# A change to a kernel

A Trainium2 kernel in Tile. Each change is traced through the code before it is run; then its result is given, and at the end why.

## The inputs

From the reference program:

~~~python
D_MODEL = 1024
BATCH = 1
SEQ = 512
DEPTH = 1
D_RNN = 1024
RNN_BLOCKS = 4
RNN_BW = D_RNN // RNN_BLOCKS
CONV_W = 4
LRU_C = 8.0
ATT_GROUPS = ((128, 1), (512, 4), (2048, 16))
N_GROUPS = len(ATT_GROUPS)
ATT_HEADS = 8
ATT_HEAD_DIM = 64
ATT_W = ATT_HEADS * ATT_HEAD_DIM
ATT_BLOCK = 128
OFF_XR = 0
OFF_YR = OFF_XR + D_RNN
OFF_Q = OFF_YR + D_RNN
OFF_K = OFF_Q + N_GROUPS * ATT_W
OFF_V = OFF_K + N_GROUPS * ATT_W
OFF_GA = OFF_V + N_GROUPS * ATT_W
OFF_GB = OFF_GA + D_MODEL
N_IN = OFF_GB + D_MODEL
N_EXPERTS = 32
TOP_K = 4
D_FF = D_MODEL
SWIGLU_ALPHA = 1.702
SWIGLU_LIMIT = 7.0
MOE_BLOCK = 128
PLE_DIM = 256
ALPHA = (2.0 * DEPTH) ** 0.25
BETA = (8.0 * DEPTH) ** -0.25
LN_EPS = 1e-5
kernel_name = 'hybrid_rglru_dilated_attn_moe_deepnorm'
_first_inputs = setup_inputs
_narrow_inputs = setup_inputs
~~~

The reference program's inputs, by name, type and shape:

~~~text
x: float32 [1, 512, 1024]
p: float32 [1, 1, 512, 256]
w_in: float32 [1, 1024, 8704]
conv_w: float32 [1, 4, 1024]
conv_b: float32 [1, 1024]
w_rg: float32 [1, 4, 256, 256]
b_rg: float32 [1, 1024]
w_ig: float32 [1, 4, 256, 256]
b_ig: float32 [1, 1024]
lru_lambda: float32 [1, 1024]
w_rnn_out: float32 [1, 1024, 1024]
w_att_out: float32 [1, 512, 1024]
w_out: float32 [1, 1024, 1024]
ln1_g: float32 [1, 1024]
ln1_b: float32 [1, 1024]
w_router: float32 [1, 1024, 32]
b_router: float32 [1, 32]
w_gate: float32 [1, 32, 1024, 1024]
b_gate: float32 [1, 32, 1024]
w_up: float32 [1, 32, 1024, 1024]
b_up: float32 [1, 32, 1024]
w_down: float32 [1, 32, 1024, 1024]
b_down: float32 [1, 32, 1024]
ln2_g: float32 [1, 1024]
ln2_b: float32 [1, 1024]
w_ple: float32 [1, 256, 1024]
w_ple_gate: float32 [1, 1024, 1024]
b_ple_gate: float32 [1, 1024]
ln3_g: float32 [1, 1024]
ln3_b: float32 [1, 1024]
~~~

## The kernel

This version passes the check below. Parts that the changes do not touch are left out, as marked.

~~~python
import math
from collections import deque
from contextlib import ExitStack
import concourse.bass as bass
import concourse.tile as tile
from concourse import mybir
from concourse.masks import make_identity
F32 = mybir.dt.float32
F32R = mybir.dt.float32r
BF16 = mybir.dt.bfloat16
I32 = mybir.dt.int32
U32 = mybir.dt.uint32
AF = mybir.ActivationFunctionType
OP = mybir.AluOpType
AX = mybir.AxisListType
PSUM = bass.MemoryType.PSUM
S = 512
D = 1024
KT = D // 128
R = 4
HEADS = 8
NG = 3
AW = 512
OFF_XR, OFF_YR, OFF_Q, OFF_K, OFF_V, OFF_GA, OFF_GB = 0, 1024, 2048, 3584, 5120, 6656, 7680
E = 32
TOP = 4
PLE = 256
SM = 64
ALPHA = 2.0 ** 0.25
EPS = 1e-5
NEG = -1e30
class InOrder:
    def __init__(self, tc, engine):
        self.tc, self.engine, self.on = tc, engine, False
    def __getattr__(self, name):
        method = getattr(self.engine, name)
        def call(*args, **kw):
            ins = method(*args, **kw)
            return self.tc.keep_in_program_order(ins) if self.on else ins
        return call
class TwoBanks:
    def __init__(self, tiles):
        self.tiles = tiles
    def __getitem__(self, key):
        return self.tiles[key[1].start // 512]
def build(tc, a, out):
    nc = tc.nc
    V, A, T = [InOrder(tc, engine) for engine in (nc.vector, nc.scalar, nc.tensor)]
    G = nc.gpsimd
    w_in = a["w_in"][0]
    def hi_lo(hi, lo, src):
        A.activation(hi, src, AF.Copy)
        V.tensor_tensor(lo, src, hi.bitcast(F32), op=OP.subtract)
    def mm3(ps, lhs, rhs, first, last):
        T.matmul(ps, lhs[0], rhs[0], start=first, stop=False)
        T.matmul(ps, lhs[0], rhs[1], start=False, stop=False)
        T.matmul(ps, lhs[1], rhs[0], start=False, stop=last)
    stacks = []
    def stack():
        stacks.append(ExitStack())
        return stacks[-1]
    top = stack()
    const = top.enter_context(tc.tile_pool(name="const", bufs=1))
    ident = const.tile([128, 128], F32, name="ident")
    make_identity(nc, ident)
    dram = top.enter_context(tc.tile_pool(name="dram", bufs=1, space=bass.MemoryType.DRAM))
    tab = dram.tile([S, D], F32, name="tab")
    gtab = dram.tile([S, E], F32, name="gtab")
    ytok = dram.tile([S * TOP, D], F32, name="ytok")
    stab = dram.tile([E // 2 * (128 + SM), 1], I32, name="stab")
    pled = dram.tile([S, D], F32, name="pled")
    phase1 = stack()
    wp = phase1.enter_context(tc.tile_pool(name="w", bufs=2))
    def w_load(parts, kt=KT):
        n = sum(p.shape[1] for p in parts)
        raw = wp.tile([128, kt, n], F32, name="wraw", bufs=2)
        c = 0
        for p in parts:
            m = p.shape[1]
            nc.sync.dma_start(raw[:, :, c:c + m], p.rearrange("(k p) n -> p k n", p=128))
            c += m
        return raw
    def w_split(raw, into=None):
        _, kt, n = raw.shape
        if into is None:
            into = [wp.tile([128, kt, n], F32R, name=name) for name in ("whi", "wlo")]
        hi, lo = into
        for k in range(0, kt, 4):
            c = slice(k, min(k + 4, kt))
            hi_lo(hi[:, c], lo[:, c], raw[:, c])
        return hi, lo
    def w_unit(parts, kt=KT, into=None):
        return w_split(w_load(parts, kt), into)
    def run_units(units):
        ws = [w_unit(*units[0][:2])]
        for n, (_, _, use) in enumerate(units):
            if n + 1 < len(units):
                ws.append(w_unit(*units[n + 1][:2]))
            use(ws[n])
    bgu = const.tile([128, D], F32R, name="bgu")
    bdn = const.tile([128, D], F32R, name="bdn")
    xt_st = stack()
    xtp = xt_st.enter_context(tc.tile_pool(name="xt", bufs=1))
    xth = xtp.tile([128, KT, S], F32R, name="xth")
    xtl = xtp.tile([128, KT, S], F32R, name="xtl")
    x_v = a["x"][0].rearrange("(r i) d -> i r d", r=R)
    out_v = out[0].rearrange("(r i) d -> i r d", r=R)
    def project(ps, w, m, ks=range(KT)):
        c = slice(m * 128, m * 128 + 128)
        for k in ks:
            mm3(ps, (w[0][:, k, c], w[1][:, k, c]), (xth[:, k], xtl[:, k]), k == 0, k == KT - 1)
    o_st = stack()
    op_ = o_st.enter_context(tc.tile_pool(name="o", bufs=1))
    def o_tile(p, dt=F32):
        return op_.tile([128, S], dt, name=f"o{p}", tag=f"o{p}")
    def gh_tile(n, dt=F32):
        return op_.tile([128, 2, S], dt, name=f"gh{n}", tag=f"gh{n}")
    ot = [o_tile(p) for p in range(4)]
    att = stack()
    ap_ = att.enter_context(tc.tile_pool(name="att", bufs=2))
    mk = att.enter_context(tc.tile_pool(name="mask", bufs=1))
    dr = att.enter_context(tc.tile_pool(name="attd", bufs=2, space=bass.MemoryType.DRAM))
    ps_p = att.enter_context(tc.tile_pool(name="psp", bufs=2, space=PSUM))
    ps_s = att.enter_context(tc.tile_pool(name="pss", bufs=2, space=PSUM))
    ps_t = att.enter_context(tc.tile_pool(name="pst", bufs=2, space=PSUM))
    ps_o = att.enter_context(tc.tile_pool(name="pso", bufs=1, space=PSUM))
    mask0 = mk.tile([128, 256], F32, name="mask0")
    mask12 = mk.tile([128, 2, 128], F32, name="mask12")
    with tc.tile_pool(name="mtmp", bufs=1) as mt:
        di = mt.tile([128, 256], I32, name="di")
        G.iota(di, pattern=[[-1, 256]], base=128, channel_multiplier=1)
        df = mt.tile([128, 256], F32, name="df")
        V.tensor_copy(df, di)
        d4 = mt.tile([128, 128], I32, name="d4")
        V.tensor_scalar(d4, di[:, 128:], 3, None, op0=OP.bitwise_and)
        d4f = mt.tile([128, 128], F32, name="d4f")
        V.tensor_copy(d4f, d4)
        t0 = mt.tile([128, 256], F32, name="t0")
# ... lines 139 to 144 left out
    def blk(n):
        return slice(n * 128, n * 128 + 128)
    def cls(r):
        return slice(r, S, R)
    def qkv_items(p, st):
        def cols(off, g, n=128):
            return w_in[:, off + g * AW + p * 128: off + g * AW + p * 128 + n]
        def to_q(g, ps):
            A.activation(st["q"][:, g], ps, AF.Copy)
        def to_k(g, ps):
            A.activation(st["k"][0:64, g, 0], ps[0:64], AF.Copy)
            V.tensor_copy(st["k"][64:128, g, 1], ps[64:128])
        def qk_item(n, ps=None):
            if n == 0:
                st["q"] = ap_.tile([128, NG, S], F32, name="q")
                st["k"] = ap_.tile([128, NG, 2, S], F32, name="k")
# ... lines 161 to 164 left out
            if ps is None:
                if n % 2 == 0:
                    st["w"] = w_unit([cols(off, g) for off, g, _ in todo[n:n + 2]])
                ps = ps_p.tile([128, S], F32, name="pp")
                project(ps, st["w"], n % (st["w"][0].shape[2] // 128))
            todo[n][2](todo[n][1], ps)
        def v0_item(n):
            if n == 0:
                st["w"] = w_unit([cols(OFF_V, 0, 256)])
                st["v0"] = ap_.tile([128, R, 256], F32, name="v0")
            ps = ps_p.tile([128, 2, 256], F32, name="pp")
            for j in range(2):
                c = blk(n + j)
                for k in range(KT):
                    mm3(ps[:, j], (xth[:, k, c], xtl[:, k, c]), (st["w"][0][:, k], st["w"][1][:, k]),
                        k == 0, k == KT - 1)
            A.activation(st["v0"][:, n:n + 2], ps, AF.Copy)
        def v12_item(classes):
            if classes[0] == 0:
                st["w12"] = [w_unit([cols(OFF_V, g, 256)[half * 512:half * 512 + 512] for g in (1, 2)], 4)
                             for half in range(2)]
                st["v12"] = ap_.tile([128, R, 512], F32, name="v12")
            pss = [ps_p.tile([128, 512], F32, name="pp") for _ in classes]
# ... lines 188 to 200 left out
    def gate_items():
        w = []
        def item(c):
            if c % 2 == 0:
                w.append(w_unit([w_in[:, OFF_YR + c * 128:OFF_YR + c * 128 + 256]]))
            ps = ps_p.tile([128, S], F32, name="pp")
            project(ps, w[-1], c % 2)
            A.activation(gh[c // 2][:, c % 2], ps, AF.Gelu_apprx_tanh)
        return [lambda c=c: item(c) for c in range(KT)]
    def att_a(p, n, st):
        if n == 0:
            st["st"] = ap_.tile([128, 2, R, 4], F32, name="st")
            st["u"] = ap_.tile([128, 2, R, 2, 64], F32, name="u")
# ... lines 214 to 216 left out
        s0 = ps_s.tile([128, 2, 256], F32, name="s")
# ... lines 218 to 220 left out
        s12 = ps_s.tile([128, 2, 256], F32, name="s")
# ... lines 222 to 224 left out
        nm = ap_.tile([128, 2, 2], F32, name="nm")
        for side, (s, mask, c) in enumerate(((s0, mask0, lo), (s12, mask12.rearrange("p a b -> p (a b)"), 0))):
            m = ap_.tile([128, 2, 256], F32, name=f"sm{side}")
# ... lines 228 to 235 left out
        if n == R - 1:
            t = st["other"] = ap_.tile([128, 2, R, 4], F32, name="other")
            d = [dr.tile([S, 4], F32, name=f"d{side}") for side in range(2)]
# ... lines 239 to 244 left out
    def att_b(n, sm):
        pts = []
        for side in range(2):
            bs = range(2) if n or side else (1,)
            tp = ps_t.tile([128, 2, 2, 128], F32, name="pt")
# ... lines 250 to 252 left out
            pt = ap_.tile([128, 2, 2, 128], F32, name=f"pt{side}")
# ... lines 254 to 260 left out
    def att_c(p, n, st, pts):
        o = ps_o.tile([128, 2, 2, 64], F32, name="o")
        v0, v12 = [sts[p - p % 2][key] for key in ("v0", "v12")]
        for h in range(2):
            c = p % 2 * 128 + h * 64
            for b in range(2) if n else (1,):
                T.matmul(o[:, 0, h], pts[0][:, h, b], v0[:, n - 1 + b, c:c + 64], start=b == 0 or n == 0, stop=b == 1)
        for h in range(2):
            for g in range(2):
                c = g * 256 + p % 2 * 128 + h * 64
                T.matmul(o[:, 1, h], pts[1][:, h, g], v12[:, n, c:c + 64], start=g == 0, stop=g == 1)
        A.activation(st["u"][:, :, n], o, AF.Copy)
    def att_d(p, st):
        own, other = st["st"], st["other"]
        top_ = ap_.tile([128, 2, R, 2], F32, name="top")
        V.tensor_tensor(top_, own[..., 0:2], other[..., 0:2], op=OP.max)
        e = ap_.tile([128, 2, 2, R, 2], F32, name="e")
        z = ap_.tile([128, 2, R, 2], F32, name="z")
# ... lines 279 to 288 left out
        oT = ps_o.tile([128, S], F32, name="oT")
# ... lines 290 to 306 left out
    for q in range(4):
        for kk in range(2):
            k = 2 * q + kk
            tp = ps_t.tile([128, S], F32, name="pt")
# ... lines 311 to 313 left out
        if q == 0:
            w = w_split(raw[0])
            ps = ps_p.tile([128, S], F32, name="pp")
# ... lines 317 to 348 left out
    mgp = mg_st.enter_context(tc.tile_pool(name="mg", bufs=1, side="right"))
    def mg_tile(j, c, dt=F32):
        return mgp.tile([128, S], dt, name=f"mg{j}_{c}", tag=f"mg{j}_{c}")
# ... lines 352 to 354 left out
    fp = mid.enter_context(tc.tile_pool(name="mid", bufs=2))
    oth = fp.tile([128, 4, S], F32R, name="oth", bufs=1)
    ghh = fp.tile([128, KT, S], F32R, name="ghh", bufs=1)
    otl, ghl = [], []
    mid_ps = stack()
    ps_p = mid_ps.enter_context(tc.tile_pool(name="psp", bufs=4, space=PSUM))
    ps_g = mid_ps.enter_context(tc.tile_pool(name="psg", bufs=4, space=PSUM))
    rnn = stack()
    r1 = rnn.enter_context(tc.tile_pool(name="rnn1", bufs=1))
    rp = rnn.enter_context(tc.tile_pool(name="rnn", bufs=2))
    pr = r1.tile([64, 128], F32, name="pr")
# ... lines 366 to 368 left out
    tp = ps_g.tile([128, 64], F32, name="pg")
    T.transpose(tp, pr, ident[:64, :64])
    par = r1.tile([128, 8, 8], F32, name="par")
    V.tensor_copy(par.rearrange("p j c -> p (j c)"), tp)
    lam = par[:, 7]
    sp = {n: r1.tile([128, 8], F32, name="sp_" + n) for n in ("z", "d", "w", "w2", "s", "m", "c", "c4")}
# ... lines 375 to 390 left out
    def rnn_in(n, w):
        xc[n] = rp.tile([128, 2, S], F32, name="xc")
        xcs[n] = [rp.tile([128, 2, S], F32R, name=name, bufs=1) for name in ("xch", "xcl")]
        for m in range(2):
            c = 2 * n + m
            ps = ps_p.tile([128, S], F32, name="pp")
            project(ps, w, m)
            xr = rp.tile([128, S + 3], F32, name="xr")
# ... lines 399 to 405 left out
    def rnn_out(n, w):
        r, g, q = [rp.tile([128, 2, S], F32, name="t_" + k, bufs=1) for k in "rgq"]
        for j, (t, row) in enumerate(((g, 6), (r, 5))):
            for m in range(2):
                c = slice(j * 256 + m * 128, j * 256 + m * 128 + 128)
                ps = ps_g.tile([128, S], F32, name="pg")
# ... lines 412 to 434 left out
    def gate(j, u, w):
        for m in range(2):
            ps = ps_p.tile([128, S], F32, name="pp")
            project(ps, w, m)
            A.activation(gates[j][2 * u + m], ps, AF.Sigmoid)
    def cols(w, u):
        return [w[:, u * 256:u * 256 + 256]]
# ... lines 442 to 452 left out
    bt = bt_st.enter_context(tc.tile_pool(name="bt", bufs=1))
    braw = bt.tile([128, 2, D], F32, name="braw")
# ... lines 455 to 467 left out
    lor = bt.tile([128, D], F32R, name="lor")
# ... lines 469 to 473 left out
    zero = bt.tile([128, D], F32, name="zero")
# ... lines 475 to 477 left out
    none = bt.tile([128, stab.shape[0] // 128], I32, name="none")
    G.memset(none, S * TOP)
    G.dma_start(stab.rearrange("(p n) o -> p (n o)", p=128), none)
    def branch(w, u, src, g, after):
        kt = len(src[1])
        for m in range(2):
            c = slice(m * 128, m * 128 + 128)
            ps = ps_p.tile([128, S], F32, name="pp")
            for k in range(kt):
                mm3(ps, (w[0][:, k, c], w[1][:, k, c]), (src[0][:, k], src[1][k]), k == 0, k == kt - 1)
            V.tensor_tensor(g[2 * u + m], g[2 * u + m], ps, op=OP.mult)
            after(2 * u + m)
    def merge(c):
        g = fp.tile([128, S], F32, name="g")
        V.tensor_tensor(g, gates[0][c], gates[1][c], op=OP.add)
        mgh[c], mgl[c] = [mg_tile(j, c, F32R) for j in range(2)]
        hi_lo(mgh[c], mgl[c], g)
    units = []
    for u in range(4):
# ... lines 497 to 506 left out
    w3 = ring.enter_context(tc.tile_pool(name="w3", bufs=1))
    wr_p = ring.enter_context(tc.tile_pool(name="ring", bufs=2))
    mo = stack()
    mp = mo.enter_context(tc.tile_pool(name="moe1", bufs=1))
    slots = {"wraw": (wp, 2), "ring": (wr_p, 4), "ringb": (wr_p, 2)}
    order = deque(["ring"] * 4 + ["ring2"] * 2 + ["wraw"] * 2)
    w_n = [0]
    def w_pair(shape):
        w_n[0] += 1
        pool = w3 if w_n[0] % 3 == 0 else wp
        return [pool.tile(shape, F32R, name=name) for name in ("whi", "wlo")]
    def slot(tag, shape, dt=F32):
        pool, m = slots[tag]
        return pool.tile(shape, dt, name=tag, tag=tag, bufs=m)
    def next_slot(shape):
        order.rotate(-1)
        return slot(order[-1], shape)
    mats, regs = {}, {}
    srcs = {"g": a["w_gate"][0], "u": a["w_up"][0], "d": a["w_down"][0]}
    loads = deque([(0, "g"), (0, "u")])
    for e in range(E):
        loads += [(e + 1, "g"), (e, "d"), (e + 1, "u")] if e < E - 2 else []
    loads += [(E - 1, "g"), (E - 1, "u"), (E - 2, "d")]
    loads = deque((e, k, q) for e, k in loads for q in range(4))
    perm = mp.tile([1, E], I32, name="perm")
    def load_next(n=4):
        for _ in range(min(n, len(loads))):
            e, k, q = loads.popleft()
            t = next_slot([128, 2, D])
            if e and e not in regs:
                regs[e] = nc.values_load(perm[0:1, e:e + 1], engines=[mybir.EngineType.SP], min_val=0, max_val=E - 1,
                                         skip_runtime_bounds_check_because="a permutation of the experts")
            src = srcs[k][bass.ds(regs[e], 1)].rearrange("o (p k) f -> p (o k) f", k=KT) if e else \
                srcs[k][0].rearrange("(p k) f -> p k f", k=KT)
            nc.sync.dma_start(t, src[:, 2 * q:2 * q + 2])
            mats[e, k, q] = t
    x1_st = stack()
    x1p = x1_st.enter_context(tc.tile_pool(name="x1", bufs=1))
    rt = x1_st.enter_context(tc.tile_pool(name="rt", bufs=2))
    acc = mp.tile([128, R, D], F32, name="acc")
    x1 = acc
    epst = mp.tile([128, 1], F32, name="epst")
    V.memset(epst, EPS)
    ps_r = ps_g
    def bcast(ap, shape):
        return ap.to_broadcast(shape)
    def row(src):
        return src.rearrange("(o d) -> o d", o=1)
    def norm(pool, x, st, g, b):
        mv = pool.tile([128, 2], F32, name="mv", bufs=2)
        V.bn_aggr(mv, st)
        rs = pool.tile([128, 1], F32, name="rs", bufs=2)
        A.activation(rs, mv[:, 1:2], AF.Sqrt, bias=epst)
        V.scalar_tensor_tensor(x, x, mv[:, 0:1], g, op0=OP.subtract, op1=OP.mult)
        V.reciprocal(rs, rs)
        V.scalar_tensor_tensor(x, x, rs, b, op0=OP.mult, op1=OP.add)
    ln1 = x1p.tile([128, 2, D], F32, name="ln1")
# ... lines 564 to 567 left out
    st1 = x1p.tile([128, R, 4, 6], F32, name="st1")
    wro = x1p.tile([128, KT, E], F32, name="wro")
    nc.sync.dma_start(wro, a["w_router"][0].rearrange("(p k) e -> p k e", k=KT))
    bro = x1p.tile([E, 1], F32, name="bro")
    nc.sync.dma_start(bro, a["b_router"][0].rearrange("(e o) -> e o", o=1))
    ie = x1p.tile([128, E], F32, name="ie")
    G.iota(ie, pattern=[[1, E]], base=0, channel_multiplier=0, allow_small_or_imprecise_dtypes=True)
    ip = mp.tile([128, 1], F32, name="ip")
    G.iota(ip, pattern=[[0, 1]], base=0, channel_multiplier=1, allow_small_or_imprecise_dtypes=True)
    ip2 = mp.tile([128, 1], F32, name="ip2")
    V.tensor_scalar(ip2, ip, 63.5, -64.0, op0=OP.is_gt, op1=OP.mult)
    V.tensor_tensor(ip2, ip2, ip, op=OP.add)
    two = mp.tile([128, SM], F32, name="two")
    V.tensor_tensor(two, ident[:, 0:SM], ident[:, SM:128], op=OP.add)
    first = mp.tile([128, 1], F32R, name="first")
    V.memset(first.bitcast(F32), 0.0)
    V.memset(first.bitcast(F32)[0:1], 1.0)
    pick = mp.tile([128, E], F32R, name="pick")
    V.memset(pick.bitcast(F32), 0.0)
    pickb = {k: mp.tile([128, E], F32R, name="pick_" + k) for k in "gu"}
    for t in pickb.values():
        V.memset(t.bitcast(F32), 0.0)
    half = x1p.tile([E, E // 2, 2], F32, name="half")
    V.memset(half[:, :, 0], 1.0)
    V.memset(half[:, :, 1], 0.5)
    selb = mp.tile([128, 128], F32R, name="selb")
    V.memset(selb.bitcast(F32)[96:128], 0.0)
    V.memset(selb.bitcast(F32)[96:98], 1.0)
    mT = x1p.tile([E, S], F32, name="mT")
    one = x1p.tile([E, 1], F32, name="one")
    V.memset(one, 1.0)
    eidx = x1p.tile([E, 1], F32, name="eidx")
    V.tensor_scalar(eidx, ip[0:E], 0.25, None, op0=OP.add)
    own = x1p.tile([E, 1], F32, name="own")
    V.scalar_tensor_tensor(own, ident[0:E, 0:1], -1e5, ip[0:E], op0=OP.mult, op1=OP.add)
    gst = mp.tile([96, S], F32R, name="gst")
    cum = mp.tile([128, S], F32R, name="cum")
    V.memset(cum.bitcast(F32), 0.0)
    gd = mp.tile([128, R, E], F32, name="gd")
    ohs = mp.tile([128, R, TOP, E], F32, name="ohs")
    evs = mp.tile([128, R, TOP], F32, name="evs")
    picks = []
    def route(r):
        c = slice(r * 128, r * 128 + 128)
        xt1 = rt.tile([128, KT, 128], F32, name="xt1", bufs=1)
        xv = x1[:, r].rearrange("p (q k) -> p k q", k=KT)
        for j in range(2):
            tp = ps_r.tile([128, 4, 128], F32, name="pg")
            for k in range(4):
                T.transpose(tp[:, k], xv[:, 4 * j + k], ident)
            if j:
                V.tensor_copy(xt1[:, 4 * j:4 * j + 4], tp)
            else:
                A.activation(xt1[:, 4 * j:4 * j + 4], tp, AF.Copy)
        lp = ps_r.tile([E, 128], F32, name="pg")
        for k in range(KT):
            T.matmul(lp, wro[:, k], xt1[:, k], start=k == 0, stop=k == KT - 1)
        lT = rt.tile([E, 128], F32, name="lT")
        A.activation(lT, lp, AF.Identity, bias=bro)
        lq = ps_r.tile([128, E], F32, name="pg")
        T.transpose(lq, lT, ident[:E, :E])
        lg = rt.tile([128, E], F32, name="lg")
        V.tensor_copy(lg, lq)
        v8 = rt.tile([128, 8], F32, name="v8", bufs=R)
        i8 = rt.tile([128, 8], U32, name="i8")
        V.max(v8, lg)
        V.max_index(i8, v8, lg)
        idf = rt.tile([128, TOP], F32, name="idf")
        V.tensor_copy(idf, i8[:, :TOP])
        sh = [128, TOP, E]
        oh = ohs[:, r]
        V.tensor_tensor(oh, bcast(ie[:, None, :], sh), bcast(idf[:, :, None], sh), op=OP.is_equal)
        mm = rt.tile([128, E], F32, name="mm")
        V.tensor_reduce(mm, oh.rearrange("p k e -> p e k"), axis=AX.X, op=OP.add)
        tq = ps_r.tile([E, 128], F32, name="pg")
        T.transpose(tq, mm, ident)
        V.tensor_copy(mT[:, c], tq)
        picks.append(v8)
    def weigh(r):
        v8, oh, ev = picks[r], rt.tile([128, TOP, E], F32, name="oh"), evs[:, r]
        sh = [128, TOP, E]
        nv = rt.tile([128, 1], F32, name="nv")
        V.tensor_scalar(nv, v8[:, 0:1], -1.0, None, op0=OP.mult)
        es = rt.tile([128, 1], F32, name="es")
        A.activation(ev, v8[:, :TOP], AF.Exp, bias=nv, accum_out=es)
        V.reciprocal(es, es)
        V.tensor_scalar(ev, ev, es, None, op0=OP.mult)
        V.tensor_tensor(oh, ohs[:, r], bcast(ev[:, :, None], sh), op=OP.mult)
        V.tensor_reduce(gd[:, r], oh.rearrange("p k e -> p e k"), axis=AX.X, op=OP.add)
        A.dma_start(gtab[r * 128:r * 128 + 128], gd[:, r])
    def small(e):
        return e % 2 == 1
    def on_chip(e):
        return e >= E - 2
    sel, wts, poss = {}, {}, {}
    def index(e, cb):
        T.matmul(cb, bcast(pick[:, e:e + 1] if e else first, [128, 128]), cum, start=True, stop=True)
        pos = mp.tile([128, 1], F32, name="pos", bufs=2)
        V.tensor_scalar(cb, cb, ip2 if small(e) else ip, None, op0=OP.is_le, op1=OP.add, accum_out=pos)
        sel[e] = mp.tile([128, 1], I32, name="idx", bufs=4)
        V.tensor_copy(sel[e], pos)
    def fetch(into, src, idx, n=128):
        G.indirect_dma_start(out=into[:n], out_offset=None, in_=src,
                             in_offset=bass.IndirectOffsetOnAxis(ap=idx[:n], axis=0),
                             bounds_check=src.shape[0] - 1, oob_is_err=False)
    def gather(e):
        idx = sel[e] if e in sel else toks[:, e:e + 1]
        if small(e):
            fetch(xgs, tab, idx, SM)
        else:
            fetch(xg, tab, idx)
        if on_chip(e):
            wtg = mp.tile([128, E], F32, name="wtg", bufs=2)
            G.memset(wtg, 0.0)
            fetch(wtg, gtab, idx)
            wts[e] = wtg
    wo = []
    for u in range(4):
        into = w_pair([128, KT, 256]) if u < 3 else [slot("ring", [128, KT, 256], F32R) for _ in range(2)]
        wo.append(w_unit(cols(a["w_out"][0], u), into=into))
    pw = w_unit([a["w_ple"][0]], kt=2, into=[slot("ringb", [128, 2, D], F32R) for _ in range(2)])
    p4 = slot("wraw", [128, R, PLE])
    nc.sync.dma_start(p4, a["p"][0, 0].rearrange("(r i) c -> i r c", r=R))
    pT = [x1p.tile([128, 2, S], F32R, name=f"pT{j}") for j in range(2)]
    for k in range(2):
        tp = ps_r.tile([128, S], F32, name="pg")
        for r in range(R):
            T.transpose(tp[:, r * 128:r * 128 + 128], p4[:, r, k * 128:k * 128 + 128], ident)
        hi_lo(pT[0][:, k], pT[1][:, k], tp)
    load_next(2)
    for r in range(R):
        t = slice(r * 128, r * 128 + 128)
        for u in range(4):
            c = slice(u * 256, u * 256 + 256)
            ps = ps_p.tile([128, 256], F32, name="pp")
# ... lines 703 to 712 left out
    mr = mr_st.enter_context(tc.tile_pool(name="mr", bufs=2, side="right"))
    slots["ring2"] = (mr, 2)
    xg = mr.tile([128, D], F32, name="xg", bufs=1)
    G.memset(xg, 0.0)
    xgs = mr.tile([128, D], F32, name="xgs", bufs=1)
    G.memset(xgs, 0.0)
    load_next(6)
    for r in range(R - 1):
        weigh(r)
# ... lines 722 to 724 left out
    index(0, ps_r.tile([128, S], F32, name="pg"))
    gather(0)
    def col(name):
        return x1p.tile([E, 1], F32, name=name)
    n_e = cum.bitcast(F32)[0:E, S - 1:S]
    key, keyq, rank, pos_e, t16 = [col(n) for n in ("key", "keyq", "rank", "pos_e", "t16")]
    cap = mp.tile([E, 1], F32, name="cap")
    ones = x1p.tile([E, 128], F32, name="ones")
    V.memset(ones, 1.0)
    V.tensor_scalar(key, n_e, 32.0, own, op0=OP.mult, op1=OP.subtract)
    V.tensor_scalar(keyq, key, 0.25, None, op0=OP.add)
    def across(v, n):
        dg = x1p.tile([E, E], F32, name="dg", bufs=2)
        V.tensor_scalar(dg, ident[:E, :E], v, None, op0=OP.mult)
        ps = ps_r.tile([n, E], F32, name="pg")
        T.matmul(ps, ones[:, 0:n], dg, start=True, stop=True)
        return ps
    jk = x1p.tile([E, E], F32, name="jk")
    V.tensor_scalar(jk, across(key, E), keyq, None, op0=OP.is_gt, op1=OP.add, accum_out=rank)
    V.tensor_scalar(t16, rank, E / 2 - 0.5, None, op0=OP.is_gt)
    V.tensor_scalar(pos_e, t16, float(1 - E), None, op0=OP.mult)
# ... lines 746 to 749 left out
    tq = ps_r.tile([1, E], F32, name="pg")
    T.matmul(tq, eidx, pk, start=True, stop=True)
    V.tensor_copy(perm, tq)
    hv = half.rearrange("e a b -> e (a b)")
# ... lines 754 to 757 left out
    tq = ps_r.tile([1, E], F32, name="pg")
    T.transpose(tq, t16, ident[:E, :E])
    big = mp.tile([1, 1], F32, name="big")
    V.tensor_reduce(big, tq, axis=AX.X, op=OP.max)
    V.tensor_scalar(big, big, 0.0, None, op0=OP.max)
    bigi = mp.tile([1, 1], I32, name="bigi")
    V.tensor_copy(bigi, big)
    rows = mp.tile([128, 3, E], F32, name="rows")
# ... lines 766 to 770 left out
    for r in range(R):
        c = slice(r * 128, r * 128 + 128)
        for j in range(2):
            h = slice(512 * j, 512 * j + 512)
            ps = ps_p.tile([128, 512], F32, name="pp")
# ... lines 776 to 782 left out
    mw = wk_st.enter_context(tc.tile_pool(name="mw", bufs=2))
    ps_g = wk_st.enter_context(tc.tile_pool(name="psg", bufs=1, space=PSUM))
    ps_u = wk_st.enter_context(tc.tile_pool(name="psu", bufs=1, space=PSUM))
    ps_y = wk_st.enter_context(tc.tile_pool(name="psy", bufs=2, space=PSUM))
    ps_t = wk_st.enter_context(tc.tile_pool(name="pst", bufs=1, space=PSUM))
    HS = [slice(0, 512), slice(512, 1024)]
    def numbers(t):
        G.iota(t, pattern=[[1, S]], base=0, channel_multiplier=0, allow_small_or_imprecise_dtypes=True)
        return t
    def turned(src):
        v = src.rearrange("p (q k) -> p k q", k=KT)
        tp = ps_t.tile([128, KT, 128], F32, name="pt")
        for k in range(KT):
            T.transpose(tp[:, k], v[:, k], ident)
        return tp
    def homes(name, n, whole=False):
        pool = mw if n else mr
        return [pool.tile([128, KT, 128], F32 if whole else F32R, name=name + p, bufs=1) for p in ("h" if whole else "hl")]
    def into_homes(into, tp, j):
        c = slice(4 * j, 4 * j + 4)
        if len(into) == 1:
            A.activation(into[0][:, c], tp[:, c], AF.Copy)
        else:
            hi_lo(into[0][:, c], into[1][:, c], tp[:, c])
    def turn(name, src, n, whole=False):
        tp, into = turned(src), homes(name, n, whole)
        for j in range(2):
            into_homes(into, tp, j)
        return into
    def halves(name, src, pool):
        t = pool.tile([128, KT, 128], F32R, name=name, bufs=1)
        hi_lo(t[:, :, 0:SM], t[:, :, SM:], src)
        return [t]
    def fold(ps):
        s = mw.tile([128, KT, 128], F32, name="gs", bufs=1)
        for j, h in enumerate(HS):
            A.activation(s[:, :, j * 64:j * 64 + 64], ps[:, h].rearrange("p (q k) -> p k q", k=KT), AF.Copy)
        def to_psum():
            tp = ps_t.tile([128, KT, SM], F32, name="pt")
            for k in range(KT):
                T.matmul(tp[:, k], s[:, k], two, start=True, stop=True)
            return tp
        return to_psum
    pairs = {}
    to_split = deque(key for e, k in [(0, "g")] + [u for e in range(E - 1) for u in (
        ((e, "u"), (e + 1, "g"), (e, "d")) if e < E - 2 else ((e, "u"), (e + 1, "g"), (e + 1, "u")))]
        for key in [(e, k, q) for q in range(4)])
    pair_at = deque(["wp", "w3", "wp", "ringb"])
    def split_ahead():
        if to_split and to_split[0] == (E - 3, "d", 0) and "ringb" in pair_at:
            pair_at.remove("ringb")
        if not to_split or len(pairs) >= len(pair_at):
            return
        key = to_split.popleft()
        at = pair_at[0]
        pair_at.rotate(-1)
        shape = [128, 2, D]
        if at == "ringb":
            pair = [slot("ringb", shape, F32R) for _ in range(2)]
        else:
            pair = [{"wp": wp, "w3": w3}[at].tile(shape, F32R, name=name) for name in ("whi", "wlo")]
        hi_lo(*pair, mats.pop(key))
        pairs[key] = pair
        load_next(1)
    def products(ps, key, terms, first):
        q = key[2]
        for kk in range(2):
            k = 2 * q + kk
            for n, (x, w) in enumerate(terms):
                for h in HS:
                    T.matmul(ps[:, h], x[:, k], w[:, kk, h], start=first and k == 0 and n == 0,
                             stop=k == KT - 1 and n == len(terms) - 1)
    def terms3(lhs, hi, lo):
        return ((lhs[0], hi), (lhs[0], lo)) + tuple((x, hi) for x in lhs[1:])
    def bias_row(ps, e, kind):
        for h in HS:
            T.matmul(ps[:, h], bcast(pickb[kind][:, e:e + 1], [128, 128]), bgu[:, h], start=True, stop=False)
    def times(ps, lhs, e, k, pre={}, post={}):
        bias = k in "gu"
        if bias:
            bias_row(ps, e, k)
        for q in range(4):
            for task in pre.get(q, ()):
                task()
            split_ahead()
            products(ps, (e, k, q), terms3(lhs, *pairs.pop((e, k, q))), not bias)
            for task in post.get(q, ()):
                task()
    def times_whole(ps, lhs, key, between=None):
        for q in range(4):
            products(ps, (*key, q), ((lhs[0].bitcast(F32), mats.pop((*key, q))),), True)
            load_next(1)
            if between:
                between(q)
    def times_over(ps, lhs, k):
        for q in range(4):
            hi, lo = [slot("ringb", [128, 2, D], F32R) for _ in range(2)]
            for kk, part in enumerate(mats.pop((-1, k, q))):
                hi_lo(hi[:, kk], lo[:, kk], part)
            products(ps, (-1, k, q), terms3(lhs, hi, lo), True)
    C7 = 7.0 / (1.0 + math.exp(-1.702 * 7.0))
    xT, sg, hT, ys, psd, tps, ups = {}, {}, {}, {}, {}, {}, {}
    def x_turn(e):
        tps[e] = turned(xgs if small(e) else xg)
    def x_homes(e, j):
        if j == 0 and on_chip(e):
            wt = mw.tile([128, 1], F32, name="wt")
            junk = mw.tile([128, E], F32, name="oh", bufs=1)
            V.scalar_tensor_tensor(junk, rows[:, 0], float(e), wts[e], op0=OP.is_equal, op1=OP.mult, accum_out=wt)
            wts[e] = wt
            position(e)
        if small(e):
            if j == 0:
                xT[e] = halves("xh", tps.pop(e)[:, :, 0:SM], mw)
        else:
            if j == 0:
                xT[e] = homes("x", 0)
            into_homes(xT[e], tps[e], j)
    def gate_out(e):
        ps = psd.pop((e, "g"))
        if small(e):
            ups[e, "g"] = fold(ps)
            return
        sg[e] = mw.tile([128, D], F32, name="sg", bufs=1)
        for h in HS:
            A.activation(sg[e][:, h], ps[:, h], AF.Gelu_apprx_sigmoid)
    def gate_fold(e):
        tps[e] = ups.pop((e, "g"))()
    def gelu(e):
        sg[e] = mw.tile([128, KT, SM], F32, name="sg", bufs=1)
        A.activation(sg[e], tps.pop(e), AF.Gelu_apprx_sigmoid)
    def up_out(e, j):
        ps, s, h = psd[e, "u"], sg[e], HS[j]
        V.tensor_scalar(ps[:, h], ps[:, h], 8.0, -6.0, op0=OP.min, op1=OP.max)
        V.scalar_tensor_tensor(s[:, h], s[:, h], C7, ps[:, h], op0=OP.min, op1=OP.mult)
    def h_turn(e):
        psd.pop((e, "u"))
        tps[e] = turned(sg.pop(e))
    def h_homes(e, j):
        if j == 0:
            hT[e] = homes("h", 1, e == E - 2)
        into_homes(hT[e], tps[e], j)
    def up_fold(e):
        tps[e] = ups.pop((e, "u"))()
    def up_in(e):
        ups[e, "u"] = fold(psd.pop((e, "u")))
    def up_small(e):
        tp, t = tps.pop(e), sg[e]
        V.tensor_scalar(tp, tp, 8.0, -6.0, op0=OP.min, op1=OP.max)
        V.scalar_tensor_tensor(t, t, C7, tp, op0=OP.min, op1=OP.mult)
    def h_small(e):
        hT[e] = halves("hh", sg.pop(e), mw)
    def store(e, y, n):
        G.indirect_dma_start(out=ytok, out_offset=bass.IndirectOffsetOnAxis(ap=slotn[:n, e:e + 1], axis=0),
                             in_=y, in_offset=None, bounds_check=S * TOP - 1, oob_is_err=False)
    def result(e):
        ps = psd.pop((e, "d"))
        if small(e):
            y, low = [mw.tile([SM, D], F32, name=name, bufs=1) for name in ("yh", "gs")]
# ... lines 942 to 946 left out
        else:
            y = mw.tile([128, D], F32, name="yh", bufs=1)
# ... lines 949 to 951 left out
    def finish(ps, pos, wt, iS, names=("yh", "gs", "xh")):
        yh, yl, put = [mw.tile([128, n], F32R, name=name, bufs=1) for name, n in zip(names, (D, D, S))]
        V.tensor_scalar(put, iS, pos, None, op0=OP.is_equal)
        for h in HS:
            A.activation(yh[:, h], ps[:, h], AF.Copy, scale=wt)
            V.scalar_tensor_tensor(yl[:, h], ps[:, h], wt, yh[:, h].bitcast(F32), op0=OP.mult, op1=OP.subtract)
        return yh, yl, put
    def down_whole(e, between):
        if e == E - 1:
            ps = ps_g.tile([128, D], F32, name="pg")
            names = ("yh", "gs", "xh")
        else:
            ps = TwoBanks([ps_y.tile([128, 512], F32, name="py") for _ in range(2)])
            names = ("hh", "hl", "sg")
        times_whole(ps, hT.pop(e), (e, "d"), between)
        ys[e] = finish(ps, poss[e], wts[e], iS, names)
    def place(ps, e, r, h, first, last):
        yh, yl, put = ys[e]
        c = slice(r * 128, r * 128 + 128)
        T.matmul(ps, put[:, c], yh[:, h], start=first, stop=False)
        T.matmul(ps, put[:, c], yl[:, h], start=False, stop=last)
    got = {}
    def bring(r, k):
        n = r * TOP + k
        if n % 2 == 0:
            got[n // 2] = slot(("ringb", "ring")[n // 2 % 2], [128, 2, D])
            G.dma_start(got[n // 2], ytok.rearrange("(r i k) d -> r i k d", r=R, k=TOP)[r][:, k:k + 2])
    def add(r, k):
        n = r * TOP + k
        V.scalar_tensor_tensor(acc[:, r], got[n // 2][:, n % 2], evs[:, r, k:k + 1], acc[:, r], op0=OP.mult, op1=OP.add)
    srow = mp.tile([128, R * TOP], I32, name="srow")
    rown = mp.tile([128, R * TOP], I32, name="rown")
    G.iota(rown.rearrange("p (r k) -> p r k", r=R), pattern=[[128 * TOP, R], [1, TOP]], base=0, channel_multiplier=TOP)
    slotn = mp.tile([128, E], I32, name="slotn")
    toks = mp.tile([128, E], I32, name="toks")
    def token_rows():
        cT, far, where = [mw.tile([128, R, E], F32, name=name, bufs=1) for name in ("xh", "hl", "hh")]
        yrow = mw.tile([128, R * TOP], F32, name="gpos", bufs=1)
        tq = ps_y.tile([128, R, E], F32, name="py")
# ... lines 991 to 1003 left out
    def fill(n):
        ins = G.indirect_dma_start(out=stab, out_offset=bass.IndirectOffsetOnAxis(ap=srow[:, n:n + 1], axis=0),
                             in_=rown[:, n:n + 1], in_offset=None, bounds_check=stab.shape[0] - 1, oob_is_err=False)
        tc.declare_no_dep(ins.ins, group="fills", reason="no two choices share a slot")
        tc.add_to_no_dep_group("fills", ins.ins)
    def slot_rows():
        v = stab.rearrange("(j c) o -> c (j o)", c=128 + SM)
        pairs_ = slotn.rearrange("p (j t) -> p j t", t=2)
        G.dma_start(pairs_[:, :, 0], v[0:128])
        for rows_ in (slice(0, SM), slice(SM, 128)):
            G.dma_start(pairs_[rows_, :, 1], v[128:])
    def slot_tokens():
        V.tensor_scalar(toks, slotn, 2, None, op0=OP.logical_shift_right)
    def position(e):
        poss[e] = mp.tile([128, 1], F32, name="pos", bufs=2)
        V.tensor_copy(poss[e], toks[:, e:e + 1])
    def turned_gates():
        tq = ps_y.tile([E, S], F32, name="py")
        for r in range(R):
            T.transpose(tq[:, r * 128:r * 128 + 128], gd[:, r], ident)
        A.activation(gst[0:E], tq, AF.Copy)
        A.activation(gst[E:2 * E], tq, AF.Copy)
        V.tensor_tensor(gst[2 * E:3 * E], tq, gst[0:E].bitcast(F32), op=OP.subtract)
    most = nc.values_load(bigi[0:1, 0:1], min_val=0, max_val=S,
                          skip_runtime_bounds_check_because="a count of tokens")
    with tc.If(most > 0):
        cumd = dram.tile([E, S], F32, name="cumd")
        eyed = dram.tile([E, E], F32, name="eyed")
        capd = dram.tile([E, 1], F32, name="capd")
# ... lines 1033 to 1035 left out
        sl, sl0 = [mw.tile([128, 1], F32, name=name, bufs=1) for name in ("sl", "sl0")]
        V.tensor_copy(sl0, ip)
        with tc.For_i(0, (S - SM) // 128 + 1, 1):
            with tc.For_i(0, E, 1) as e:
                de = bass.ds(e, 1)
                cb = mw.tile([128, S], F32, name="hl", bufs=1)
# ... lines 1042 to 1044 left out
                pos = mw.tile([128, 1], F32, name="gpos", bufs=1)
                V.tensor_scalar(cb, cb, sl, None, op0=OP.is_le, op1=OP.add, accum_out=pos)
                idx = mw.tile([128, 1], I32, name="gidx", bufs=1)
                V.tensor_copy(idx, pos)
                fetch(xg, tab, idx)
                wtg = mw.tile([128, E], F32, name="gwtg", bufs=1)
                V.memset(wtg, 0.0)
                fetch(wtg, gtab, idx)
                oh = mw.tile([128, E], F32, name="oh", bufs=1)
                nc.sync.dma_start(oh, eyed[de].to_broadcast([128, E]))
                wt = mw.tile([128, 1], F32, name="gwt", bufs=1)
# ... lines 1056 to 1058 left out
                h = mw.tile([128, D], F32, name="sg", bufs=1)
                for k, bias in (("g", "b_gate"), ("u", "b_up"), ("d", None)):
                    src = srcs[k][de].rearrange("o (p k) f -> p (o k) f", k=KT)
                    for q in range(4):
                        mats[-1, k, q] = [mw.tile([128, D], F32, name=name, bufs=1) for name in ("xh", "gs")]
                        for kk, t in enumerate(mats[-1, k, q]):
                            G.dma_start(t, src[:, 2 * q + kk])
                    ps = {"g": ps_g, "u": ps_u, "d": ps_g}[k].tile([128, D], F32, name={"g": "pg", "u": "pu", "d": "pg"}[k])
                    times_over(ps, lhs, k)
                    if bias:
                        br = mw.tile([128, D], F32, name="yh", bufs=1)
# ... lines 1070 to 1078 left out
                ys[-1] = finish(ps, pos, wt, numbers(mw.tile([128, S], F32, name="hl", bufs=1)))
                for r in range(R):
                    for c in HS:
                        ps = ps_y.tile([128, 512], F32, name="py")
# ... lines 1083 to 1089 left out
    for _ in range(2):
        split_ahead()
# ... lines 1092 to 1094 left out
    index(1, ps_y.tile([128, S], F32, name="py"))
    gather(1)
    split_ahead()
    def direct(e):
        index(e, ps_y.tile([128, S], F32, name="py"))
    def plan(*tasks):
        by = {}
        for q, task, *args in tasks:
            by.setdefault(q, []).append(lambda task=task, args=args: task(*args))
        return by
    def gate_mm(e, pre, post):
        psd[e, "g"] = ps_g.tile([128, D], F32, name="pg")
        times(psd[e, "g"], xT[e], e, "g", pre, post)
    def up_mm(e, pre, post):
        psd[e, "u"] = ps_u.tile([128, D], F32, name="pu")
        times(psd[e, "u"], xT.pop(e), e, "u", pre, post)
    def down_mm(e, pre, post):
        psd[e, "d"] = TwoBanks([ps_y.tile([128, 512], F32, name="py") for _ in range(2)])
        times(psd[e, "d"], hT[e], e, "d", pre, post)
        del hT[e]
    def scale(q):
        V.tensor_scalar(acc[:, q], acc[:, q], ALPHA, None, op0=OP.mult)
    def first_rows():
        for _ in range(2):
            order.remove("ring")
    gate_mm(0, {}, plan((0, direct, 2), (0, gather, 2), (1, token_rows), *[(1, fill, n) for n in range(R * TOP)],
                        (2, direct, 3), (3, turned_gates)))
    gate_out(0)
    for e in range(E - 1):
# ... lines 1124 to 1131 left out
        pre.append((2, x_homes, f, 0))
        if not small(f):
            pre.append((3, x_homes, f, 1))
        post = [t for t in post if len(t) < 3 or t[2] < E]
        if last:
            post += [(q, bring, n // TOP, n % TOP) for q in range(4) for n in (2 * q, 2 * q + 1)]
# ... lines 1138 to 1149 left out
        pre, post = [], []
        if not small(e):
            pre.append((0, h_homes, e, 1))
        pre.append((0, gate_out, f))
        if small(f):
            post.append((1, gate_fold, f))
            pre.append((3, gelu, f))
        if not last:
            down_mm(e, plan(*pre), plan(*post))
        else:
# ... lines 1160 to 1162 left out
    WG = [128, KT, 256]
    wg = []
    wgv = a["w_ple_gate"][0].rearrange("(p k) n -> p k n", k=KT)
    loads += [(E - 1, "d", q) for q in range(4)]
    load_next(2)
    for u in range(4):
        t = w3.tile(WG, F32, name=("whi", "wlo")[u]) if u < 2 else slot("ring2", WG)
        nc.sync.dma_start(t, wgv[:, :, u * 256:u * 256 + 256])
        wg.append(t)
        if u == 1:
            load_next(2)
    def ln_rows(names, tag):
        t = slot(tag, [128, 2, D])
        for j, name in enumerate(names):
            nc.sync.dma_start(t[:, j], bcast(row(a[name][0]), [128, D]))
        return t[:, 0], t[:, 1]
    def rows_of(src, tag):
        got = []
        for r in range(R):
            if r % 2 == 0:
                t = slot(tag, [128, 2, D])
            nc.sync.dma_start(t[:, r % 2], src[r * 128:r * 128 + 128])
            got.append(t[:, r % 2])
        return got
    lns = []
    def wg_split(u):
        if u < 2:
            pair = [wp.tile(WG, F32R, name=name) for name in ("whi", "wlo")]
        elif u == 2:
            pair = [w3.tile(WG, F32R, name=name) for name in ("whi", "wlo")]
        else:
            pair = [slot("wraw", WG, F32R) for _ in range(2)]
        hi_lo(*pair, wg[u])
        wg[u] = pair
    def in_down(q):
        if q == 0:
            up_fold(E - 1)
        if q == 1:
            up_small(E - 1)
            hT[E - 1] = halves("xh", sg.pop(E - 1), mr)
        if q in (1, 2):
            for k in (2 * q - 2, 2 * q - 1):
                add(1, k)
                bring(3, k)
    up_in(E - 1)
    down_whole(E - 2, in_down)
    sums = [ps_u.tile([128, D], F32, name="pu"), TwoBanks([ps_y.tile([128, 512], F32, name="py") for _ in HS])]
    def bias_rows(ps, r, h):
        T.matmul(ps, gst[:, r * 128:r * 128 + 128], bdn[0:96, h], start=True, stop=False)
        place(ps, E - 2, r, h, False, False)
    tiny = mp.tile([128, 1], F32, name="tiny")
    def in_last(q):
        if q < 2:
            for h in HS:
                bias_rows(sums[q][:, h], q, h)
        wg_split(q)
        if q in (1, 2):
            for k in (2 * q - 2, 2 * q - 1):
                add(2, k)
        if q == 1:
            lns.append(ln_rows(("ln2_g", "ln2_b"), "ringb"))
        if q == 2:
            A.activation(tiny, epst, AF.Sqrt)
# ... lines 1226 to 1229 left out
    part = mp.tile([128, 2, R, 2], F32, name="part")
    rest = mp.tile([128, 2, R, 3], F32, name="rest")
    st3 = mp.tile([128, 4, 6], F32, name="st3")
    def place_last(r):
        if r == 2:
            sums.append(ps_g.tile([128, D], F32, name="pg"))
        elif r == 3:
            sums.append(TwoBanks([ps_y.tile([128, 512], F32, name="py") for _ in HS]))
        for h in HS:
            ps = sums[r][:, h]
            if r > 1:
                bias_rows(ps, r, h)
            place(ps, E - 1, r, h, False, True)
    def mean(r, n):
        nm = rest[:, n, r, 0:1]
        V.tensor_tensor(nm, part[:, n, r, 0:1], part[:, n, r, 1:2], op=OP.add)
        V.tensor_scalar(nm, nm, -1.0 / D, None, op0=OP.mult)
    def add_sums(r):
        for j, h in enumerate(HS):
            V.tensor_tensor_reduce(acc[:, r, h], acc[:, r, h], sums[r][:, h], 1.0, 0.0, OP.add, OP.add,
                                   part[:, 0, r, j:j + 1])
        mean(r, 0)
    def norm_a(r, n):
        nm, sq, rs = [rest[:, n, r, j:j + 1] for j in range(3)]
        A.activation(scratch[:, 0], acc[:, r], AF.Square, bias=nm, accum_out=sq)
        V.scalar_tensor_tensor(scratch[:, 1], acc[:, r], nm, lns[n][0], op0=OP.add, op1=OP.mult)
    def norm_b(r, n):
        sq, rs = [rest[:, n, r, j:j + 1] for j in (1, 2)]
        A.activation(rs, sq, AF.Sqrt, scale=1.0 / D, bias=epst)
        V.reciprocal(rs, rs)
        V.scalar_tensor_tensor(acc[:, r], scratch[:, 1], rs, lns[n][1], op0=OP.mult, op1=OP.add)
    def columns(r, u, ps, x):
        hi, lo = wg[u]
        T.matmul(ps, selb[96:128], bdn[96:128, u * 256:u * 256 + 256], start=True, stop=False)
        for k in range(KT):
            mm3(ps, (x[0][:, k], x[1][:, k]), (hi[:, k], lo[:, k]), False, k == KT - 1)
    def embed(r, ps, c, g, **kw):
        A.activation(g[:, c], ps, AF.Sigmoid)
        V.tensor_tensor(g[:, c], g[:, c], plev[r][:, c], op=OP.mult)
        V.scalar_tensor_tensor(acc[:, r, c], acc[:, r, c], ALPHA, g[:, c], op0=OP.mult, op1=OP.add, **kw)
    def embed_block(r):
        g = mw.tile([128, D], F32, name="sg", bufs=1)
        for j, h in enumerate(HS):
            embed(r, pss[r][:, h], h, g, accum_out=part[:, 1, r, j:j + 1])
        mean(r, 1)
        norm_a(r, 1)
# ... lines 1276 to 1288 left out
    for r in range(R - 1):
        pss.append((ps_g if r % 2 else ps_u).tile([128, D], F32, name="pg" if r % 2 else "pu"))
# ... lines 1291 to 1307 left out
    ps4 = [ps_g.tile([128, D], F32, name="pg"), ps_t.tile([128, D], F32, name="pt")]
    ps4 = [ps[:, 0:256] for ps in ps4 + [ps_y.tile([128, 512], F32, name="py") for _ in range(2)]]
    for u in range(4):
        c = slice(u * 256, u * 256 + 256)
        columns(r, u, ps4[u], xs[r])
        if u == 0:
# ... lines 1314 to 1316 left out
            g = mw.tile([128, D], F32, name="sg", bufs=1)
        embed(r, ps4[u], c, g)
        V.bn_stats(st3[:, u], acc[:, r, c])
    mv = mp.tile([128, 2], F32, name="mv", bufs=2)
    rs = mp.tile([128, 1], F32, name="rs", bufs=2)
# ... lines 1322 to 1331 left out
def kernel(**inputs):
# ... lines 1333 to 1337 left out
    for name, value in inputs.items():
        v = np.ascontiguousarray(value)
        arrays[f"in_{name}_dram"] = v
        args[name] = nc.dram_tensor(f"in_{name}_dram", v.shape, mybir.dt.from_np(v.dtype),
                                    kind="ExternalInput").ap()
    out = nc.dram_tensor("out_0_dram", (1, S, D), F32, kind="ExternalOutput").ap()
# ... lines 1344 to 1348 left out
~~~

## The check

Each version is built for the chip and then run in the instruction-level simulator with its race detector on. The run must end, and the outputs must be finite and agree with the reference within bounds. A version can fail by a data race, a semaphore race, a deadlock, NaN or inf, wrong values, a read of memory that it has not written, or a refusal by the build. The simulator fills memory that was never written with NaN and refuses most reads of bytes that still belong to an earlier tile. Tile gives a tile its slot at its first write; tiles of one tag take their slots in the order in which the code first writes them, while other ready work may be reordered; a deadlock over slots is found when the kernel is built.

## Change 1, to the kernel above

~~~diff
--- before.py
+++ after.py
@@ -540,6 +540,27 @@
                 srcs[k][0].rearrange("(p k) f -> p k f", k=KT)
             nc.sync.dma_start(t, src[:, 2 * q:2 * q + 2])
             mats[e, k, q] = t
+    pairs = {}
+    to_split = deque(key for e, k in [(0, "g")] + [u for e in range(E - 1) for u in (
+        ((e, "u"), (e + 1, "g"), (e, "d")) if e < E - 2 else ((e, "u"), (e + 1, "g"), (e + 1, "u")))]
+        for key in [(e, k, q) for q in range(4)])
+    pair_at = deque(["wp", "w3", "wp", "ringb"])
+    def split_ahead(ahead=1):
+        if to_split and to_split[0] == (E - 3, "d", 0) and "ringb" in pair_at:
+            pair_at.remove("ringb")
+        if not to_split or len(pairs) >= len(pair_at):
+            return
+        key = to_split.popleft()
+        at = pair_at[0]
+        pair_at.rotate(-1)
+        shape = [128, 2, D]
+        if at == "ringb":
+            pair = [slot("ringb", shape, F32R) for _ in range(2)]
+        else:
+            pair = [{"wp": wp, "w3": w3}[at].tile(shape, F32R, name=name) for name in ("whi", "wlo")]
+        hi_lo(*pair, mats.pop(key))
+        pairs[key] = pair
+        load_next(ahead)
     x1_st = stack()
     x1p = x1_st.enter_context(tc.tile_pool(name="x1", bufs=1))
     rt = x1_st.enter_context(tc.tile_pool(name="rt", bufs=2))
@@ -717,6 +738,8 @@
     xgs = mr.tile([128, D], F32, name="xgs", bufs=1)
     G.memset(xgs, 0.0)
     load_next(6)
+    for _ in range(2):
+        split_ahead(0)
     for r in range(R - 1):
         weigh(r)
     route(R - 1)
@@ -750,6 +773,7 @@
     tq = ps_r.tile([1, E], F32, name="pg")
     T.matmul(tq, eidx, pk, start=True, stop=True)
     V.tensor_copy(perm, tq)
+    load_next(2)
     hv = half.rearrange("e a b -> e (a b)")
     V.tensor_tensor(pickb["g"][0:E], pk, hv, op=OP.mult)
     for k, p in (("g", E), ("u", 2 * E), ("u", 3 * E)):
@@ -823,27 +847,6 @@
                 T.matmul(tp[:, k], s[:, k], two, start=True, stop=True)
             return tp
         return to_psum
-    pairs = {}
-    to_split = deque(key for e, k in [(0, "g")] + [u for e in range(E - 1) for u in (
-        ((e, "u"), (e + 1, "g"), (e, "d")) if e < E - 2 else ((e, "u"), (e + 1, "g"), (e + 1, "u")))]
-        for key in [(e, k, q) for q in range(4)])
-    pair_at = deque(["wp", "w3", "wp", "ringb"])
-    def split_ahead():
-        if to_split and to_split[0] == (E - 3, "d", 0) and "ringb" in pair_at:
-            pair_at.remove("ringb")
-        if not to_split or len(pairs) >= len(pair_at):
-            return
-        key = to_split.popleft()
-        at = pair_at[0]
-        pair_at.rotate(-1)
-        shape = [128, 2, D]
-        if at == "ringb":
-            pair = [slot("ringb", shape, F32R) for _ in range(2)]
-        else:
-            pair = [{"wp": wp, "w3": w3}[at].tile(shape, F32R, name=name) for name in ("whi", "wlo")]
-        hi_lo(*pair, mats.pop(key))
-        pairs[key] = pair
-        load_next(1)
     def products(ps, key, terms, first):
         q = key[2]
         for kk in range(2):
@@ -1087,8 +1090,7 @@
         gather(0)
     for engine in (V, A, T):
         engine.on = True
-    for _ in range(2):
-        split_ahead()
+    split_ahead()
     x_turn(0)
     for j in range(2):
         x_homes(0, j)
~~~

### Trace

1. Hunks in order.
 - Hunk 1 defines `pairs`, `to_split`, `pair_at` and `split_ahead(ahead=1)` right after `load_next`. It names tags `whi`/`wlo` in `wp` and `w3`, tag `ringb`, and `mats`.
 - Hunk 2 adds two `split_ahead(0)` after `load_next(6)`.
 - Hunk 3 adds `load_next(2)` after `V.tensor_copy(perm, tq)`.
 - Hunk 4 removes the old definitions.
 - Hunk 5 turns two `split_ahead()` after the `If` into one.

2. Names. The body uses `slot`, `wp`, `w3`, `hi_lo`, `mats`, `load_next`, `E` and `F32R`, all bound earlier. The later build-level `key = col(...)` does not reach the local `key`. No printed line rebinds `pairs`; `slot_rows` uses `pairs_`. The names hold.

3. Are the split sources loaded? The first `load_next(2)` brings L0, L1 = (0,g,0), (0,g,1) into `ring`. `load_next(6)` brings L2, L3 into `ring`, L4, L5 into `ring2`, and L6, L7 into `wraw`. The two early splits pop (0,g,0) and (0,g,1), written by `nc.sync.dma_start(t, ...)`. Both keys exist, and Tile adds the waits on those DMAs.

4. Does an early split read `perm` too soon? `split_ahead(0)` calls `load_next(0)`; `min(0, len(loads))` is 0, so no load and no `values_load` occur. L8 = (1,g,0) is the first to need `regs[1]`, and it now follows `V.tensor_copy(perm, tq)`, which writes all 32 entries. Tile orders that read after the write.

5. Destination slots. `wo[0..2]` come from three consecutive `w_pair` calls, of which exactly one goes to `w3` and two to `wp`. The early splits take one `wp` pair and the single `w3` pair. Could `wo` still be needed later? The output-projection loop over `r` and `u` precedes the splits, though its body is partly left out. L2 and L3 in the passing code also need `wo[3]`'s two `ring` slots, so `wo[3]` must already be finished by then. The `for j in range(2)` loop is the place for `pw`, which lives in `ringb`. No printed line between these points requests `whi` or `wlo`, so no cycle appears.

6. Ring slots. The four `ring` buffers went to `wo[3]` hi, `wo[3]` lo, L0, L1, then L2 and L3 over two of these, whichever are released first. `load_next(2)` puts L8 and L9 over the other two. The readers of L0 and L1 are the two early `hi_lo` calls, already traced, and those of `wo[3]` are traced before them. The SP stream waits for `perm`, whose producers do not need L8 or L9. The write-after-read is closed by Tile's slot release.

7. Across the `If`. The pairs in `wp` and `w3` now live through both loops. The loop body takes `ringb`, `mw`, `xg` and PSUM tiles; printed lines there never take `wp` or `w3`. `mats[-1, ...]` keys are popped by `times_over` and collide with nothing. `ringb` is not taken early, so `pw` and the loop's hi/lo tiles are undisturbed.

8. Register lifetime. `regs[1]` is made before the `If` and reused after it for L10 = (1,g,2) and L11. Does the loop variable `e` overwrite it? Both are values from the builder, with register allocation automatic, and no printed line rewrites the register. The Trainium skill does not say more about registers across loops; a small risk remains.

9. Counts. The passing code did 2 splits, then 1 after `gather(1)`, then the fourth at q=0 of `times`. Now it is 2 early, 1, then 1 after `gather(1)`: four pairs at wp, w3, wp, ringb. At q=0, `len(pairs) >= len(pair_at)` is 4 >= 4, so it returns. `times` pops (0,g,0), leaving 3. At q=1 the fifth split goes to `wp`, over the popped pair, exactly as before. Loads: 8 + 2 + 1 + 1 = 12 in both versions when q=0 ends. L10 overwrites L2 after the third split and L11 overwrites L3 after the fourth. A middle trip and the final removal of `ringb` at (E-3,d,0) start from identical state.

10. In-order mode. The fourth split now precedes `bias_row` of `gate_mm(0)`. That row is TensorE work into `ps_g`, while the split is ScalarE and VectorE work into `ringb`. The earlier users, `pw` and the loop's tiles, are traced already, so the split waits for no later matmul.

11. Operands. `hi_lo` has the same shapes, [128,2,1024], 8 KiB per partition, equal to `[128, KT, 256]`. No tag grows and no engine meets a new kind of operand.

12. Forecast. No fault was found. The riskiest new access is L8's use of `regs[1]` ahead of the `If`; `V.tensor_copy(perm, tq)` just above it closes the data side. Hidden projection lines and the register's life across the loops leave modest doubt. The version should pass.

Verdict before the run: it passes the check (chance of passing: 84 in 100).

### Result

The version passed the check. It also gave the right result on a Trainium2 chip.

## Why change 1 passed

A near version read memory that it had not written, or went out of bounds:

~~~text
RuntimeError: Attempt to read data for sbuf tensor perm_4069 (id: 383) accessed memory that's potentially conflicting with
  - ghh_2489 (line 357, 
~~~

From that version to this one:

~~~diff
--- before.py
+++ after.py
@@ -546,5 +546,5 @@
         for key in [(e, k, q) for q in range(4)])
     pair_at = deque(["wp", "w3", "wp", "ringb"])
-    def split_ahead():
+    def split_ahead(ahead=1):
         if to_split and to_split[0] == (E - 3, "d", 0) and "ringb" in pair_at:
             pair_at.remove("ringb")
@@ -561,5 +561,5 @@
         hi_lo(*pair, mats.pop(key))
         pairs[key] = pair
-        load_next(1)
+        load_next(ahead)
     x1_st = stack()
     x1p = x1_st.enter_context(tc.tile_pool(name="x1", bufs=1))
@@ -740,5 +740,5 @@
     load_next(6)
     for _ in range(2):
-        split_ahead()
+        split_ahead(0)
     for r in range(R - 1):
         weigh(r)
@@ -774,4 +774,5 @@
     T.matmul(tq, eidx, pk, start=True, stop=True)
     V.tensor_copy(perm, tq)
+    load_next(2)
     hv = half.rearrange("e a b -> e (a b)")
     V.tensor_tensor(pickb["g"][0:E], pk, hv, op=OP.mult)
~~~

The easiest place to break is the read of `perm`. Every load with `e` above 0 needs `regs[e]`, which `nc.values_load(perm[0:1, e:e + 1], ...)` fills, and `perm` is written only by `V.tensor_copy(perm, tq)`. After `load_next(2)` and `load_next(6)` the eight loads of expert 0 gate and up are issued, so the ninth, (1,g,0), is the first to read `perm`.

The two early splits stand before that copy. `split_ahead(0)` makes `load_next(0)`, whose `range(min(0, len(loads)))` is empty, and the two owed loads come from `load_next(2)` straight after the copy.

The near version called `split_ahead()` there, with `load_next(1)` inside, so (1,g,0) was requested while `perm` had no writer. Its message says the read of `perm_4069` met bytes potentially conflicting with `ghh_2489`, an earlier tile. Tile orders a read after a write already issued in the code; it cannot supply one that comes later. That the read must follow the write in the code comes from the code order, and the refusal from the message.

The slots hold too: the first two splits read tiles that their DMAs already fill, and the slots of the first two `ring` loads are reused only after those splits read them. The load count is again 12 by the end of q=0.

The trace in hindsight. The forecast was right. Step 4 decided it: `load_next(0)` issues nothing, and the first use of `regs[1]` now follows the copy into `perm`. The near version's message confirms that this was the live risk. The recount agrees: 8 + 2 + 1 + 1 = 12 loads, and four pairs before `gate_mm(0)`, so the call at q=0 returns. Step 5 rested on left-out lines for the output projection and for the place where `pw` is used, and step 7 on a loop body printed only in part. The pass settles the doubt of step 8 for these inputs only as far as they exercise it: `regs[1]` made before the `If` still served afterwards. Whether these inputs enter the loops is not printed.

To carry over. When work that also triggers prefetches is moved earlier, count the loads to find the first one whose address comes from a computed table, and check that the table's write stands before it in the code.
